# A change to a kernel

A Trainium2 kernel in Tile. Each change is traced through the code before it is run; then its result is given, and at the end why.

## The inputs

From the reference program:

~~~python
D_MODEL = 2048
BATCH = 1
SEQ = 256
DEPTH = 2
N_MIXERS = 2
N_GDN_LAYERS = (DEPTH + 1) // 2
N_DSA_LAYERS = DEPTH // 2
GDN_QK_HEADS = 16
GDN_V_HEADS = 32
GDN_DK = 128
GDN_DV = 128
GDN_CONV = 4
GDN_CHUNK = 64
GDN_QK_W = GDN_QK_HEADS * GDN_DK
GDN_V_W = GDN_V_HEADS * GDN_DV
GDN_IN_W = 2 * GDN_QK_W + 2 * GDN_V_W + 2 * GDN_V_HEADS
DSA_HEADS = 16
DSA_KV_HEADS = 4
DSA_GROUP = DSA_HEADS // DSA_KV_HEADS
DSA_DH = 128
IDX_HEADS = 16
IDX_DIM = 128
TOPK_MAX = 256
Q_BLOCK = 128
DSA_IN_W = DSA_HEADS * DSA_DH + 2 * DSA_KV_HEADS * DSA_DH + IDX_HEADS * IDX_DIM + IDX_DIM + IDX_HEADS
N_BUCKETS = 32
MAX_DISTANCE = 128
D_FF = 5120
FFN_CONV = 3
PLE_DIM = 256
DN_ALPHA = (2.0 * DEPTH) ** 0.25
DN_BETA = (8.0 * DEPTH) ** -0.25
LN_EPS = 1e-5
RMS_EPS = 1e-6
kernel_name = "hybrid_gdn_dsa_convglu_deepnorm"
~~~

The reference program's inputs, by name, type and shape:

~~~text
x: float32 [1, 256, 2048]
p: float32 [2, 1, 256, 256]
gdn_w_in: float32 [1, 2048, 12352]
gdn_conv_w: float32 [1, 4, 8192]
gdn_a_log: float32 [1, 32]
gdn_dt_bias: float32 [1, 32]
gdn_norm_g: float32 [1, 128]
gdn_w_o: float32 [1, 4096, 2048]
dsa_w_in: float32 [1, 2048, 5264]
dsa_kidx_ln_g: float32 [1, 128]
dsa_kidx_ln_b: float32 [1, 128]
dsa_w_o: float32 [1, 2048, 2048]
rel_bias: float32 [32, 16]
ln1_g: float32 [2, 2048]
ln1_b: float32 [2, 2048]
ffn_w_gate: float32 [2, 2048, 5120]
ffn_w_up: float32 [2, 2048, 5120]
ffn_conv_w: float32 [2, 3, 5120]
ffn_w_down: float32 [2, 5120, 2048]
ln2_g: float32 [2, 2048]
ln2_b: float32 [2, 2048]
ple_w_proj: float32 [2, 256, 2048]
ple_w_gate: float32 [2, 2048, 2048]
~~~

## The kernel

This version passes the check below. Parts that the changes do not touch are left out, as marked.

~~~python
import math
from contextlib import ExitStack
import numpy as np
import concourse.bass as bass
from concourse import mybir
F32 = mybir.dt.float32
F32R = mybir.dt.float32r
I32 = mybir.dt.int32
AF = mybir.ActivationFunctionType
ALU = mybir.AluOpType
PSUM = bass.MemoryType.PSUM
DRAM = bass.MemoryType.DRAM
P = 128
S = 256
D = 2048
KT = D // P
D_FF = 5120
ALPHA = 4.0 ** 0.25
LN_EPS = 1e-5
RMS_EPS = 1e-6
BIG = 3.0e38
SENT = -3.4e38
NR = 383
W_AHEAD = 1000
C_IDENT, C_TRI, C_QMIN, C_CMIN, C_CAUSAL, C_XINIT = 0, 128, 256, 384, 512, 640
B_ROWS, B_COLS, B_LEFT = 43, 12, 22
B_FROM = (0, 42, 85, P)
N_CONST = C_XINIT + B_COLS * B_ROWS
def constants():
# ... lines 30 to 44 left out
    return c, (np.arange(32)[:, None] == b[None, :]).astype(np.float32)
def bcast(ap, n, axis):
    dims = [list(x) for x in ap.ap]
    dims.insert(axis, [0, n])
    return bass.AP(tensor=ap.tensor, offset=ap.offset, ap=dims)
class Trunk:
    def __init__(self, nc, tc, ctx, t):
        self.low_last = False
        self.nc, self.tc, self.t = nc, tc, t
        pool = lambda **k: ctx.enter_context(tc.tile_pool(**k))
# ... lines 55 to 62 left out
        self.dr = pool(name="dr", bufs=2, space=DRAM)
        self.ident = self.const.tile([P, P], F32, tag="ident", name="ident")
        nc.sync.dma_start(out=self.ident, in_=t["cst"][:, C_IDENT:C_IDENT + P])
        cst = self.cst = self.cp.tile([P, C_XINIT - P], F32, tag="cst", name="cst")
# ... lines 67 to 70 left out
        self.xT = self.xtp.tile([P, KT, 2, S], F32R, tag="xT", name="xT")
        self.first, self.ready = (), {}
    def after(self, ins, to, sync=False):
        kind = mybir.DependencyClass.Sync if sync else mybir.DependencyClass.NoSync
        self.tc.add_manual_dep(ins.ins, to.ins.name, mybir.DependencyInfo(kind, mybir.DependencyReason.DATA),
                               reason="order")
    def weights(self, src, rows, nk, *cols, own=None):
# ... lines 78 to 82 left out
        raw = self.wp.tile(shape, F32, tag="raw", name="raw")
# ... lines 84 to 88 left out
        hi, lo = own or (self.hl.tile(shape, F32R, tag=k, name=k) for k in ("hi", "lo"))
        with self.tc.high_priority(offset=W_AHEAD):
# ... lines 91 to 98 left out
    def early(self, *args, own=None):
        src, rows, nk, *cols = args
        self.ready[src.tensor.name, src.offset, rows, tuple(cols)] = self.weights(*args, own=own)
    def gemm_t_steps(self, src, c0, n, x, done, kt=KT):
        nc = self.nc
        for c in range(c0, c0 + n, 256):
            w = min(256, c0 + n - c)
            nt = [(o, min(P, w - o)) for o in range(0, w, P)]
            ps = [self.mm.tile([P, 512], F32, tag="mm", name="mm_ps") for _ in nt]
            nk = 1024 // w
            for k0 in range(0, kt, nk):
# ... lines 110 to 125 left out
                if k0 + nk < kt:
                    yield
            for (o, m), q in zip(nt, ps):
                done((c - c0 + o) // P, q[:m, :])
            yield
    def gemm_steps(self, src, c0, n, x, kt, done, also=(), end=1, held=None, pin=False):
        nc = self.nc
        cols = ((c0, n), *also)
        n = sum(m for _, m in cols)
        ps = [self.mm.tile([P, 512], F32, tag="mm", name="b_ps") for _ in range(2)]
        nk = min(1 << (1024 // n).bit_length() - 1, kt)
        starts = list(range(0, kt, nk))
        for group in [[k0] for k0 in starts[:-end]] + [starts[-end:]]:
            last = group[-1] == starts[-1]
            parts = []
            for k0 in group:
                m = min(nk, kt - k0)
                hi, lo = self.weights(src, k0 * P, m, *cols)
                parts += [(k0 + k, hi[:, k, :], lo[:, k, :]) for k in range(m)]
            if last and held is not None:
                held()
            behind = self.last if last and (pin or held is not None) else None
            for halves in ((0,), (1,)) if last else (range(2),):
                for k, hi, lo in parts:
                    for a in halves:
                        xh, xl = (x(k)[:, j, a * P:(a + 1) * P] for j in range(2))
                        ins = nc.tensor.matmul(ps[a][:, :n], xh, hi, start=k == 0, stop=False)
                        if behind is not None:
                            self.after(ins, behind)
                        self.before = nc.tensor.matmul(ps[a][:, :n], xl, hi, start=False, stop=False)
                for k, hi, lo in parts:
                    for a in halves:
                        self.last = nc.tensor.matmul(ps[a][:, :n], x(k)[:, 0, a * P:(a + 1) * P], lo,
                                                     start=False, stop=k == kt - 1)
                if last:
                    done(a, ps[a][:, :n])
            yield
    def parted(self, pool, name, n):
        a = self.big.tile([P, 32, 2, S], F32R, tag="big", name=name + "A")
        b = pool.tile([P, n - 32, 2, S], F32R, tag=name + "B", name=name + "B") if n > 32 else None
        return lambda k: a[:, k] if k < 32 else b[:, k - 32]
    @staticmethod
    def go_(*steps):
        steps = list(steps)
        while steps:
            steps = [g for g in steps if next(g, steps) is not steps]
    def gemm_t(self, *args):
        self.go_(self.gemm_t_steps(*args))
    def gemm(self, *args, **how):
        self.go_(self.gemm_steps(*args, **how))
    def fold(self, pool, out, ps):
        nc = self.nc
        m = ps.shape[0]
        t = pool.tile([P, S], F32, tag="fold", name="fold", bufs=2)
        nc.scalar.activation(t[:m], ps[:, S:], AF.Copy)
        nc.vector.tensor_tensor(out, ps[:, :S], t[:m], op=ALU.add)
    def split(self, hi, lo, src):
        return (self.nc.scalar.activation(hi, src, AF.Copy),
                self.nc.vector.tensor_tensor(lo, src, hi.bitcast(F32), op=ALU.subtract))
    def to_xT(self, xT, x, a, k0, to=None):
        ps = self.sp.tile([P, 4, P], F32, tag="sp", name="t_ps")
        for k in range(4):
            self.turned = self.nc.tensor.transpose(ps[:, k], x[:, k * P:(k + 1) * P], self.ident)
            if to is not None:
                self.after(self.turned, to)
        return self.split(xT[:, k0:k0 + 4, 0, a * P:(a + 1) * P], xT[:, k0:k0 + 4, 1, a * P:(a + 1) * P], ps)
    def rows(self, pool, src, n, tag, bufs=1, start=None):
        r = pool.tile([P, n], F32, tag=tag, name=tag, bufs=bufs)
        ins = self.nc.gpsimd.dma_start(out=r, in_=bass.AP(tensor=src.tensor, offset=src.offset, ap=[[0, P], [1, n]]))
        if start is not None:
            self.after(ins, start, sync=True)
        return r
    def columns(self, pool, srcs, tag):
        nc = self.nc
        n = sum(x.shape[0] for x in srcs)
        r = pool.tile([n, P], F32, tag=tag + "_r", name=tag + "_r")
        o = 0
        for x in srcs:
            nc.gpsimd.dma_start(out=r[o:o + x.shape[0]], in_=x)
            o += x.shape[0]
        ps = self.sp.tile([P, n], F32, tag="sp", name="col_ps")
        nc.tensor.transpose(ps, r, self.ident[:n, :n])
        c = pool.tile([P, n], F32, tag=tag, name=tag)
        nc.vector.tensor_copy(c, ps)
        return c
    def residual(self, xb, ps, st):
        self.nc.vector.scalar_tensor_tensor(xb, xb, ALPHA, ps, op0=ALU.mult, op1=ALU.add)
        self.nc.vector.bn_stats(st, xb)
    def moments(self, pool, st, eps):
        nc = self.nc
        mv = pool.tile([P, 2], F32, tag="mv", name="mv", bufs=4)
        nc.vector.bn_aggr(mv, st)
        nc.vector.tensor_scalar(mv[:, 1:2], mv[:, 1:2], eps, None, op0=ALU.add)
        return mv[:, 0:1], self.rsqrt(pool, mv[:, 1:2], 1)
    def rsqrt(self, pool, z, n):
        nc = self.nc
        y = pool.tile([P, n], F32, tag=f"rs{n}", name=f"rs{n}", bufs=4)
        t = pool.tile([P, n], F32, tag=f"rt{n}", name=f"rt{n}", bufs=2)
# ... lines 224 to 232 left out
    def scale_of(self, pool, st, a):
        nc = self.nc
        mv = pool.tile([P, 2], F32, tag="lmv", name="lmv", bufs=2)
        w = pool.tile([P, 4], F32, tag="lw", name="lw", bufs=2)
# ... lines 237 to 248 left out
    def layer_norm(self, pool, g, b, gb, copies):
        nc, x, xT = self.nc, self.x, self.xT
        (_, r0, nm0), (m1, r1, _) = self.scales
        with self.tc.high_priority():
            parts, lows, pieces = [], [], []
            for k0, n in ((0, 2), (2, 2), (4, 4), (8, 4), (12, 4)):
                x0 = x[:, 0, k0 * P:(k0 + n) * P]
                pieces.append(nc.scalar.activation(x0, x0, AF.Identity, scale=r0, bias=nm0))
            for k0 in range(0, KT, 2):
                n = 2 if k0 < 4 else 0 if k0 % 4 else 4
                if n:
                    x1 = x[:, 1, k0 * P:(k0 + n) * P]
                    ins = nc.vector.tensor_scalar(x1, x1, m1, r1, op0=ALU.subtract, op1=ALU.mult)
                    if k0 >= 4:
                        self.after(pieces[k0 // 4 + 1], parts[k0 // 4 - 1])
                        self.after(ins, lows[k0 // 4 - 1])
                ps = self.sp.tile([P, 2, S], F32, tag="bk" if k0 % 4 else "sp", name="n_ps")
# ... lines 266 to 270 left out
                xb = pool.tile([P, 2, S], F32, tag="xb", name="xb", bufs=2)
                for k in range(2):
                    gk, bk = gb[:, k0 + k:k0 + k + 1], gb[:, KT + k0 + k:KT + k0 + k + 1]
                    if k0 or not k:
                        ins = nc.scalar.activation(xb[:, k], ps[:, k], AF.Identity, scale=gk, bias=bk)
                        if k0 < 4 and not k:
                            self.after(copies[k0 // 2], ins)
                    else:
                        nc.vector.tensor_scalar(xb[:, k], ps[:, k], gk, bk, op0=ALU.mult, op1=ALU.add)
                parts.append(ins)
                for k in range(2) if not k0 else (slice(0, 2),):
                    hi, lo = (xT[:, k0:k0 + 2, j][:, k] for j in range(2))
                    nc.vector.tensor_copy(hi, xb[:, k])
                    low = nc.vector.tensor_tensor(lo, xb[:, k], hi.bitcast(F32), op=ALU.subtract)
                lows.append(low)
                if k0 == 2:
                    for y, to in zip(self.split_by, (ins, low)):
                        self.after(y, to)
        def affine(pool, nb, start, bufs=1):
            cs = slice(nb * 512, (nb + 1) * 512)
            gr, br = (self.rows(pool, r[cs], 512, k, bufs, start) for r, k in ((g, "lng"), (b, "lnb")))
            def apply(halves=range(2)):
                for a in halves:
                    nc.vector.tensor_tensor(x[:, a, cs], x[:, a, cs], gr, op=ALU.mult)
                    nc.vector.tensor_tensor(x[:, a, cs], x[:, a, cs], br, op=ALU.add)
            return apply
        return affine
    def gdn_gates(self, pool, w, gk):
        nc, t = self.nc, self.t
        ab, dt, al, gr = w[:64, 0:S], w[:, 256:288], w[:, 288:320], w[:64, 320:448]
        def done(n, ps):
            with self.tc.high_priority():
                self.fold(pool, ab, ps)
# ... lines 304 to 306 left out
        ps = self.sp.tile([P, 2, 64], F32, tag="sp", name="ab_ps")
# ... lines 308 to 325 left out
        self.beta = gk.tile([P, 2, 32], F32, tag="beta", name="beta")
# ... lines 327 to 329 left out
        self.gc = gk.tile([P, 2, 32], F32, tag="gc", name="gc")
        self.ngc = gk.tile([P, 2, 32], F32, tag="ngc", name="ngc")
        self.gout = gk.tile([P, 32], F32, tag="go", name="go")
        g64 = g.rearrange("p a h -> p (a h)")
        pc = self.sp.tile([P, 256], F32, tag="sp", name="gc_ps")
        nc.tensor.matmul(pc[:, 0:64], self.tri, g64, start=True, stop=True)
        ones = pool.tile([P, P], F32, tag="y0", name="ones")
        nc.gpsimd.memset(ones, 1.0)
        nc.tensor.matmul(pc[:, 64:96], ones, g[:, 0], start=True, stop=True)
        nc.tensor.matmul(pc[:64, 128:256], g64, self.tri, start=True, stop=True)
# ... lines 340 to 343 left out
        self.grow = self.dr.tile([64, P], F32, tag="grow", name="grow", bufs=1)
        nc.gpsimd.dma_start(out=self.grow, in_=gr)
    def gdn(self, ahead):
        nc, tc, t = self.nc, self.tc, self.t
        oT = self.oT = self.big.tile([P, 32, 2, S], F32R, tag="big", name="oT")
        with tc.tile_pool(name="gk", bufs=1) as gk, tc.tile_pool(name="gw", bufs=1) as pool:
            cw = gk.tile([P, 4, 64], F32, tag="cw", name="cw")
            ng = gk.tile([P, 1], F32, tag="ng", name="ng")
            xs = [pool.tile([P, 2, 512], F32, tag=k, name="x_in", bufs=2 if k == "zs" else 1)
                  for k in ("v", "vt", "zs", "u")]
            cr = pool.tile([64, 4, P], F32, tag="y", name="cr", bufs=2)
            w = pool.tile([P, 1024], F32, tag="L", name="gates", bufs=2)
            def load(nb, to=None):
                for a in range(2):
                    nc.sync.dma_start(out=xs[nb][:, a], in_=t["x"][a * P:(a + 1) * P, nb * 512:(nb + 1) * 512])
                for a in range(2):
                    self.halves = self.to_xT(self.xT, xs[nb][:, a], a, nb * 4, to)
                later = {0: [(w[:, 256 + 32 * i:288 + 32 * i], bass.AP(tensor=t[k].tensor, offset=t[k].offset,
                                                                       ap=[[0, P], [1, 32]]))
                             for i, k in enumerate(("gdn_dt_bias", "gdn_a_log"))],
                         1: [(cr, t["gdn_conv_w"].rearrange("k (n c) -> n k c", c=P)), (self.cst, t["cst"][:, P:C_XINIT]),
                             (ng, t["gdn_norm_g"].rearrange("(p o) -> p o", o=1))]}.get(nb, ())
                for out, src in later:
                    self.after(nc.gpsimd.dma_start(out=out, in_=src), self.turned, sync=True)
            def taps(to):
                nc.gpsimd.tensor_scalar(ng, ng, 0.5, None, op0=ALU.mult)
                ps = self.sp.tile([P, 4, 64], F32, tag="sp", name="cw_ps")
                for k in range(4):
                    self.after(nc.tensor.transpose(ps[:, k], cr[:, k], self.ident[:64, :64]), to)
                nc.vector.tensor_copy(cw, ps)
            self.gdn_groups(pool, gk, cw, ng, oT, load, taps, self.gdn_gates(pool, w, gk), ahead)
    def gdn_groups(self, pool, gk, cw, ng, oT, load, taps, gates, ahead):
        nc, t = self.nc, self.t
        w_in = t["gdn_w_in"]
        pm = pool.tile([P, 8, P], F32, tag="pm", name="pm")
        nc.gpsimd.memset(pm, 0.0)
        lds = [pool.tile([P, k, n], F32, tag=f"ld{n}", name="ld")
               for k, n in ((B_ROWS, B_LEFT), (B_ROWS - B_LEFT, B_ROWS - B_LEFT))]
        for ld in lds:
            nc.gpsimd.memset(ld, 0.0)
        W = pool.tile([P, 2, 4, P], F32, tag="W", name="W")
        nc.gpsimd.memset(W, 0.0)
        pads = [pool.tile([P, 3 + S], F32, tag=f"pd{i}", name=f"pd{i}") for i in range(2)]
        for pd in pads:
            nc.gpsimd.memset(pd[:, 0:3], 0.0)
        h4 = range(4)
        five = lambda ap: ap.rearrange("p (j r) t -> p j r t", r=2)
        def conv(n0, out):
            def done(n, ps):
                pd = pads[n % 2]
                self.fold(pool, pd[:, 3:], ps)
                ac = pool.tile([P, S], F32, tag="ac", name="ac", bufs=2)
                w = cw[:, :, n0 + n]
                nc.scalar.activation(ac, pd[:, 3:], AF.Identity, scale=w[:, 3:4])
                for k in (2, 1, 0):
                    nc.vector.scalar_tensor_tensor(ac, pd[:, k:k + S], w[:, k:k + 1], ac, op0=ALU.mult, op1=ALU.add)
                o = out(n)
                nc.scalar.activation(o, ac, AF.Tanh, scale=0.5)
                nc.vector.scalar_tensor_tensor(o, o, 1.0, ac, op0=ALU.add, op1=ALU.mult)
            return done
        def decays(s):
            g = s["g"]
            dm = s["qd"] = pool.tile([P, 2, 4, P], F32, tag="qd", name="qd", bufs=2)
            nc.sync.dma_start(out=dm, in_=bass.AP(tensor=self.grow.tensor, offset=self.grow.offset + 4 * g * P,
                                                    ap=[[0, P], [32 * P, 2], [1, 4 * P]]))
            L = s["L"] = pool.tile([P, 2, 4, P], F32, tag="L", name="L", bufs=2)
            for a in range(2):
                for h in h4:
                    nc.scalar.activation(L[:, a, h], dm[:, a, h], AF.Relu, bias=self.ngc[:, a, 4 * g + h:4 * g + h + 1])
                nc.scalar.activation(L[:, a], L[:, a], AF.Exp, scale=-1.0)
        def cross(s):
            n21 = s["n21"] = pool.tile([P, 4, P], F32, tag="n21", name="n21", bufs=2)
            for h in h4:
                nc.scalar.activation(n21[:, h], s["qd"][:, 1, h], AF.Exp, bias=self.gout[:, 4 * s["g"] + h:4 * s["g"] + h + 1])
            nc.vector.tensor_tensor(five(n21), bcast(s["gram"][0][:, :, P:S], 2, 2), five(n21), op=ALU.mult)
        def causal(s):
            g, dm = s["g"], s["qd"]
            do = s["qo"] = pool.tile([P, 4, P], F32, tag="qo", name="qo")
            for h in h4:
                nc.scalar.activation(do[:, h], dm[:, 1, h], AF.Exp, bias=self.gout[:, 4 * g + h:4 * g + h + 1])
            for a in range(2):
                for h in h4:
                    gc = self.gc[:, a, 4 * g + h:4 * g + h + 1]
                    nc.vector.scalar_tensor_tensor(dm[:, a, h], dm[:, a, h], gc, self.qmin, op0=ALU.subtract, op1=ALU.min)
                nc.scalar.activation(dm[:, a], dm[:, a], AF.Exp)
            sq = s["sq"] = pool.tile([P, 2, S], F32, tag="y0", name="sq")
            nc.scalar.activation(sq, s["q"], AF.Square)
        def keys(g, rest=()):
            s = {"g": g}
            q = s["q"] = pool.tile([P, 2, S], F32, tag="q", name="q")
            k = s["k"] = pool.tile([P, 2, S], F32, tag="k", name="k")
            steps = (self.gemm_t_steps(w_in, 2048 + 256 * g, 256, self.xT, conv(16 + 2 * g, lambda n: k[:, n])),
                     self.gemm_t_steps(w_in, 256 * g, 256, self.xT, conv(2 * g, lambda n: q[:, n])))
            if not g:
                for nb in range(4):
                    load(nb, self.tail if nb else None)
                    if nb:
                        next(steps[1])
                    if nb == 3:
                        taps(self.tail)
                    self.first = self.halves
                    next(steps[0])
                next(steps[1])
                next(gates)
            for i, x in enumerate(steps):
                for j, _ in enumerate(x):
                    if i and rest:
                        rest.pop(0)()
            return s
        def gram(k, y):
            p1 = self.sp.tile([P, 2, S], F32, tag="sp", name="g1_ps")
            p2 = self.sp.tile([P, 2, P], F32, tag="sp", name="g2_ps")
            for j in range(2):
                nc.tensor.matmul(p1[:, j], k[:, j, 0:P], y[:, j], start=True, stop=True)
                nc.tensor.matmul(p2[:, j], k[:, j, P:S], y[:, j, P:S], start=True, stop=True)
            return p1, p2
        def sums(s):
            g = s["g"]
            small = lambda tag, *shape: pool.tile([P, *shape], F32, tag=tag, name=tag, bufs=2)
            ss, ik = small("ss", 4), pool.tile([P, 4], F32, tag="ik", name="ik")
            s["gram"] = gram(s["k"], s["k"])
            for a, ps in enumerate(s["gram"]):
                for h in range(2):
                    d = pool.tile([P, P], F32, tag="sqs", name="dg")
# ... lines 468 to 472 left out
            nc.vector.tensor_tensor(ik, rk, rk, op=ALU.mult)
            jar = lambda ap: bcast(ap.rearrange("p (j a) -> p a j", a=2), 2, 3)
            beta = self.beta[:, :, 4 * g:4 * g + 4].rearrange("p a (j r) -> p a j r", r=2)
            nc.vector.tensor_tensor(c, beta, jar(ik), op=ALU.mult)
# ... lines 477 to 479 left out
        def blocks(s):
            g, c, L = (s[x] for x in ("g", "c", "L"))
            p1, p2 = s["gram"]
            for a, ps in enumerate((p1, p2)):
                for h in h4:
                    nc.vector.scalar_tensor_tensor(L[:, a, h], ps[:, h // 2, 0:P], c[:, a, h // 2, h % 2:h % 2 + 1],
                                                   L[:, a, h], op0=ALU.mult, op1=ALU.mult)
            nl = B_ROWS - B_LEFT
            parts = []
            for k, n, o, tall, tag in ((B_ROWS, B_LEFT, 0, 48, "ld"), (nl, nl, B_LEFT, 32, "ldr")):
                lead = B_FROM[2] + o + tall - P
                lt = self.dr.tile([8, 3, lead + tall, n], F32, tag="lt" + tag, name="lt")
                for b, r in enumerate(B_FROM[:3]):
                    c = r + o
                    r0 = min(c, P - tall)
                    at = lead - c + r0
                    nc.sync.dma_start(out=lt[:, b, at:at + tall].rearrange("q i j -> i q j"),
                                      in_=L[r0:r0 + tall, :, :, c:c + n].rearrange("p a h j -> p (a h) j"))
                parts.append((lt, (lead + tall) * n, lead * n, k * n))
            for ld, (lt, step, at, m) in zip(lds, parts):
                for e in h4:
                    nc.sync.dma_start(out=ld[32 * e:32 * e + 24], in_=bass.AP(tensor=lt.tensor, offset=lt.offset + at,
                                                                              ap=[[step, 24], [1, m]]))
        def mixes(s):
            q, k, dm = (s[x] for x in ("q", "k", "qd"))
            p1, p2 = gram(k, q)
            for a, ps in enumerate((p1, p2)):
                nc.vector.tensor_tensor(five(dm[:, a]), bcast(ps[:, :, 0:P], 2, 2), five(dm[:, a]), op=ALU.mult)
            nc.vector.tensor_tensor(five(s["qo"]), bcast(p1[:, :, P:S], 2, 2), five(s["qo"]), op=ALU.mult)
        def squares(s):
            pss = self.sp.tile([P, 4], F32, tag="sp", name="ss_ps")
            for h in range(2):
                for a in range(2):
                    nc.tensor.matmul(pss[:, 2 * h + a:][:, 0:1], s["sq"][:, h, a * P:(a + 1) * P],
                                     self.tri[:, P - 1:P], start=True, stop=True)
            wq = s["wq"] = pool.tile([P, 2, 2], F32, tag="wq", name="wq", bufs=2)
            nc.vector.tensor_scalar(wq.rearrange("p h a -> p (h a)"), pss, 4 * RMS_EPS, RMS_EPS * 128.0,
                                    op0=ALU.add, op1=ALU.mult)
        def substitute(s):
            ld, right = lds
            xi = pool.tile([P, B_COLS, B_ROWS], F32, tag="xi", name="xi")
            nc.gpsimd.dma_start(out=xi, in_=t["cst"][:, C_XINIT:])
            for i in range(B_ROWS - 1):
                w, m = B_ROWS - 1 - i, i // 4 + 1
                col = ld[:, i + 1:, i] if i < B_LEFT else right[:, i + 1 - B_LEFT:, i - B_LEFT]
                tmp = pool.tile([P, 132], F32, tag="xt", name="xt")[:, :m * w].rearrange("p (c j) -> p c j", c=m)
                nc.gpsimd.tensor_tensor(tmp, bcast(col, m, 1), xi[:, :m, i:i + 1].to_broadcast([P, m, w]), op=ALU.mult)
                nc.gpsimd.tensor_tensor(xi[:, :m, i + 1:], xi[:, :m, i + 1:], tmp, op=ALU.subtract)
            tt = s["tt"] = self.dr.tile([32, B_COLS, 4, B_ROWS], F32, tag="tt", name="tt")
            for e in range(4):
                nc.gpsimd.dma_start(out=tt[:, :, e], in_=xi[32 * e:32 * e + 32])
        def mul(lhs, rhs, ps=None, start=None):
            ps = ps if ps is not None else self.sp.tile([P, 4, P], F32, tag="bk", name="s_ps")
            for h in h4:
                ins = nc.tensor.matmul(ps[:, h], lhs[:, h], rhs[:, h], start=True, stop=True)
                if start is not None and not h:
                    self.after(ins, start, sync=True)
            return ps
        def inverses(s):
            tt, rows = s["tt"], 4 * B_COLS
            for b, r in enumerate(B_FROM[:3]):
                r0, w = min(r, P - rows), B_FROM[b + 1] - r
                nc.gpsimd.dma_start(out=pm[r0:r0 + rows, :, r:r + w],
                                    in_=bass.AP(tensor=tt.tensor, offset=tt.offset + (b * rows - r + r0) * B_ROWS,
                                                ap=[[B_ROWS, rows], [3 * rows * B_ROWS, 8], [1, w]]))
            r1, r2 = B_FROM[1:3]
            for a in range(2):
                ps = self.sp.tile([P, 4, P - r1], F32, tag="bk", name="w_ps")
                mul(s["L"][:, a], pm[:, 4 * a:4 * a + 4, r1:], ps)
                for r, n in ((r1, r2 - r1), (r2, P - r2)):
                    nc.scalar.activation(W[:r, a, :, r:r + n], ps[:r, :, r - r1:r - r1 + n], AF.Copy)
        def begin(s):
            g = s["g"]
            v = pool.tile([P, 4, S], F32, tag="v", name="v")
            if "v" in s:
                return s["v"]
            s["v"] = self.gemm_t_steps(w_in, 4096 + 512 * g, 512, self.xT, conv(32 + 4 * g, lambda n: v[:, n])), v
            return s["v"]
        def values(s):
            g = s["g"]
            steps, v = begin(s)
            if not g:
                next(steps)
                next(gates, None)
                next(steps)
                next(steps)
                front(s)
                causal(s)
                substitute(s)
            else:
                causal(s)
                if g > 1:
                    for _ in range(3):
                        next(steps)
                mixes(s)
                next(steps)
                squares(s)
            self.go_(steps)
            vt = s["vt"] = pool.tile([P, 2, 4, P], F32, tag="vt", name="vt")
            def turn(a):
                ps = self.sp.tile([P, 4, P], F32, tag="sp", name="v_ps")
                for h in h4:
                    nc.tensor.transpose(ps[:, h], v[:, h, a * P:(a + 1) * P], self.ident)
                for h in h4:
                    nc.scalar.activation(vt[:, a, h], ps[:, h], AF.Identity, scale=s["sv"][:, a, h // 2, h % 2:h % 2 + 1])
            return [lambda: turn(0), lambda: turn(1)]
        def zgate(s, rest, behind=None):
            zs = s["zs"] = pool.tile([P, 2, 512], F32, tag="zs", name="zs", bufs=2)
            def done(a, ps):
                nc.scalar.activation(zs[:, a], ps, AF.Tanh, scale=0.5)
                nc.vector.scalar_tensor_tensor(zs[:, a], zs[:, a], 1.0, ps, op0=ALU.add, op1=ALU.mult)
            for j, _ in enumerate(self.gemm_steps(w_in, 8192 + 512 * s["g"], 512, lambda k: self.xT[:, k], KT, done)):
                if behind is not None and not j:
                    behind()
                if j > 2 and rest:
                    rest.pop(0)()
        def solve(s):
            vt = s["vt"]
            u = s["u"] = pool.tile([P, 2, 4, P], F32, tag="u", name="u")
            for a in range(2):
                rhs = vt[:, a]
                if a:
                    ps = mul(s["n21"], u[:, 0])
                    for h in h4:
                        ins = nc.vector.scalar_tensor_tensor(rhs[:, h], ps[:, h], s["nc1"][:, h:h + 1], rhs[:, h],
                                                             op0=ALU.mult, op1=ALU.add)
                y0 = pool.tile([P, 4, P], F32, tag="y0", name="y0")
                nc.scalar.activation(y0, mul(pm[:, 4 * a:4 * a + 4], rhs, start=ins if a else None), AF.Copy)
                y = y0
                for i in range(2):
                    ps = mul(W[:, a], y)
                    y = u[:, a] if i else pool.tile([P, 4, P], F32, tag="y", name="y", bufs=2)
                    nc.vector.tensor_tensor(y, y0, ps, op=ALU.subtract)
        def outputs(s):
            g, u = s["g"], s["u"]
            ss = pool.tile([P, 2, 2, 2], F32, tag="oss", name="oss", bufs=2)
            f = pool.tile([P, 2, 2, 2], F32, tag="of", name="of", bufs=2)
            parts = []
            for a in range(2):
                ps = self.sp.tile([P, 4, P], F32, tag="bk", name="o_ps")
# ... lines 620 to 623 left out
                sq = pool.tile([P, P], F32, tag="sqs", name="sqs")
                for h in h4:
                    nc.scalar.activation(sq, ps[:, h], AF.Square, accum_out=ss[:, a, h // 2, h % 2:h % 2 + 1])
                nc.vector.scalar_tensor_tensor(f[:, a], ss[:, a], 1.0 / 128, bcast(s["wq"][:, :, a], 2, 2),
                                               op0=ALU.mult, op1=ALU.add)
                parts.append(ps)
            fa = self.rsqrt(pool, f.rearrange("p a j r -> p (a j r)"), 8)
            def gate(a):
                ot = pool.tile([P, 4, P], F32, tag="y", name="ot", bufs=2)
                for h in h4:
                    ins = nc.vector.scalar_tensor_tensor(ot[:, h], parts[a][:, h], fa[:, 4 * a + h:4 * a + h + 1],
                                                         s["zs"][:, a, h * P:(h + 1) * P], op0=ALU.mult, op1=ALU.mult)
                def turn():
                    ps = self.sp.tile([P, 4, P], F32, tag="bk", name="ot_ps")
                    for h in h4:
                        t = nc.tensor.transpose(ps[:, h], ot[:, h], self.ident)
                        if not h:
                            self.after(t, ins, sync=True)
                    hi = oT[:, 4 * g:4 * g + 4, 0, a * P:(a + 1) * P]
                    lo = oT[:, 4 * g:4 * g + 4, 1, a * P:(a + 1) * P]
                    nc.scalar.activation(hi, ps, AF.Identity, scale=ng)
                    nc.vector.scalar_tensor_tensor(lo, ps, ng, hi.bitcast(F32), op0=ALU.mult, op1=ALU.subtract)
                return turn
            return [gate(a) for a in range(2)]
        def front(s):
            with self.tc.high_priority() if not s["g"] else ExitStack():
                decays(s)
                sums(s)
                blocks(s)
            cross(s)
        n, rest = keys(0), []
        for g in range(8):
            s = n
            rest += values(s)
            if not g:
                rest[:0] = [lambda: mixes(s), lambda: squares(s)]
                zgate(s, rest)
            if g < 7:
                n = keys(g + 1, rest)
                zgate(n, [], (lambda: front(n)) if g else None)
                if not g:
                    front(n)
                    for _, _ in zip(range(7), begin(n)[0]):
                        pass
            else:
                ahead(rest)
            inverses(s)
            if g < 7:
                substitute(n)
            solve(s)
            rest = outputs(s)
        for turn in rest:
            turn()
    BLOCKS = ((0, 512), (512, 512), (1024, 512), (1536, 512))
    def project_steps(self, src, h, kt, i, **how):
        c, n = self.BLOCKS[i]
        def done(a, ps):
            self.residual(self.x[:, a, c:c + n], ps, self.st[:, a, i])
            if how:
                self.scales.append(self.scale_of(self.norm, self.st, a))
        return self.gemm_steps(src, c, n, h, kt, done, **how)
    def project(self, pool, src, h, kt, g, b, prepare, lead, side=1, begun=None):
        blocks = self.BLOCKS
        self.st = pool.tile([P, 2, len(blocks), 6], F32, tag="st", name="st")
        self.norm, self.scales = pool, []
        steps = lambda i, **how: self.project_steps(src, h, kt, i, **how)
# ... lines 690 to 695 left out
        def held():
            for x in lead:
                self.early(*x)
        last = steps(len(blocks) - 1, end=2, held=held)
        for _ in range(kt // 2 - 2):
            next(last)
        with self.tc.high_priority():
            self.go_(last)
# ... lines 704 to 708 left out
    def ffn(self, i, affine):
        nc, tc, t = self.nc, self.tc, self.t
        with tc.tile_pool(name="hp", bufs=1) as hp, tc.tile_pool(name="fp", bufs=1) as pool:
            NF = D_FF // P
# ... lines 713 to 715 left out
            pads = [pool.tile([P, 2 + S], F32, tag=f"fpd{i}", name=f"fpd{i}") for i in range(2)]
            for pd in pads:
                nc.gpsimd.memset(pd[:, 0:2], 0.0)
            def gate(n, ps):
                pd = pads[n % 2]
                self.fold(pool, pd[:, 2:], ps)
                ac = gates[n] = pool.tile([P, S], F32, tag="fac", name="fac", bufs=3)
                nc.scalar.activation(ac, pd[:, 2:], AF.Identity, scale=cw[:, 2, n:n + 1])
                for k in (1, 0):
                    nc.vector.scalar_tensor_tensor(ac, pd[:, k:k + S], cw[:, k, n:n + 1], ac,
                                                   op0=ALU.mult, op1=ALU.add)
                self.mark = nc.scalar.activation(ac, ac, AF.Silu)
            def up(n, ps):
                h = pool.tile([P, S], F32, tag="fh", name="fh", bufs=2)
                self.fold(pool, h, ps)
                nc.vector.tensor_tensor(h, h, gates[n], op=ALU.mult)
                self.split(hT(n)[:, 0], hT(n)[:, 1], h)
            distances = self.distances(pool) if not i else iter(())
            for n in range(0, NF, 2):
# ... lines 735 to 741 left out
                if n % 4 == 0:
                    next(distances, None)
                if n in (6, 14, 22, 30):
                    affine(pool, n // 8, self.mark)()
            return self.project(pool, t["ffn_w_down"][i], hT, NF, t["ln2_g"][i], t["ln2_b"][i], lambda: self.fill,
                                [(t["ple_w_gate"][i], 0, 2, (c, 512)) for c in (0, 512)])
    def lead(self, i):
        return [(self.t[k][i], 0, 4, (0, 256)) for k in ("ffn_w_gate", "ffn_w_up")]
    def prepare(self, i, pool):
# ... lines 751 to 753 left out
        pw = self.pw = pool.tile([P, 2, D], F32, tag="pw", name="pw")
        pt = pw[:, 0, D - 512:].rearrange("p (a d) -> p a d", a=2)
        nc.gpsimd.dma_start(out=pt, in_=t["p"][i, 0].rearrange("(a q) d -> q a d", q=P))
        pT = pool.tile([P, 2, 2, S], F32R, tag="pT", name="pT")
        ps = self.sp.tile([P, 2, 2, P], F32, tag="sp", name="p_ps")
# ... lines 759 to 763 left out
        def fetch():
            for j in range(2):
                own = [self.xT[:, k:k + 2].rearrange("p k a s -> p k (a s)") for k in (8 + 4 * j, 10 + 4 * j)]
                self.early(t["ple_w_proj"][i], 0, 2, (left[j] * 512, 512), own=own)
        def fill():
            ins = []
            for _ in range(2):
                nb = left.pop(0)
                self.gemm(t["ple_w_proj"][i], nb * 512, 512, lambda k: pT[:, k], 2, lambda a, ps: ins.append(
                    nc.scalar.activation(pw[:, a, nb * 512:(nb + 1) * 512], ps, AF.Copy)), pin=True)
            return ins
        self.fill = fetch, fill
        return self.fill
    def ple(self, i, affine, xT=None, out=None):
        nc, tc, t, x = self.nc, self.tc, self.t, self.x
        rest = []
        def turn():
            if rest:
                rest.pop(0)()
        with tc.tile_pool(name="pp", bufs=1) as pool:
            def done(nb):
                cs = slice(nb * 512, (nb + 1) * 512)
                def f(a, ps):
                    s = pool.tile([P, 512], F32, tag="sg", name="sg", bufs=2)
                    nc.scalar.activation(s, ps, AF.Sigmoid)
                    nc.vector.tensor_tensor(s, s, self.pw[:, a, cs], op=ALU.mult)
                    nc.vector.tensor_tensor(x[:, a, cs], x[:, a, cs], s, op=ALU.add)
                    if out is not None:
                        nc.sync.dma_start(out=out[0, a * P:(a + 1) * P, cs], in_=x[:, a, cs])
                    if xT is not None:
                        rest.append(lambda: self.to_xT(xT, x[:, a, cs], a, nb * 4))
                return f
            steps = [self.gemm_steps(t["ple_w_gate"][i], nb * 512, 512, lambda k: self.xT[:, k], KT, done(nb))
                     for nb in range(4)]
            loaded = []
            load = lambda j: loaded.append(affine(pool, j, self.last, 2))
            for j in range(7):
                for a, g in enumerate(steps[:2]):
                    next(g)
                    if j in (3, 5):
                        loaded[0]((a,))
# ... lines 805 to 810 left out
            for i, g in enumerate(steps[2:]):
                for j, _ in enumerate(g):
                    if 0 < j < 7:
                        turn()
                    if not i and j in (1, 2, 4, 5):
                        loaded[0]((1 - j % 2 if j < 4 else j % 2,))
                    if not i and j in (2, 5):
                        loaded.pop(0)
                    if not i and not j:
                        load(3)
        return turn
    def distances(self, pool):
        nc, t = self.nc, self.t
        rb = pool.tile([32, 16], F32, tag="rb", name="rb")
        nc.gpsimd.dma_start(out=rb, in_=t["rel_bias"])
        oh = pool.tile([32, NR], F32, tag="xb", name="oh", bufs=2)
        nc.gpsimd.dma_start(out=oh, in_=t["onehot"])
        yield
        ps = self.sp.tile([16, NR], F32, tag="sp", name="f_ps")
        nc.tensor.matmul(ps, rb, oh, start=True, stop=True)
        fs = pool.tile([16, NR], F32, tag="xb", name="fs", bufs=2)
        nc.vector.tensor_copy(fs, ps)
        fd = self.dr.tile([16, NR], F32, tag="fd", name="fd", bufs=1)
        nc.gpsimd.dma_start(out=fd, in_=fs)
        R = 16 * NR
        fx = self.fx = self.dr.tile([P, R + 1], F32, tag="fx", name="fx", bufs=1)
        for o in range(0, R, R // 8):
            yield
            ins = nc.gpsimd.dma_start(out=fx[:, o:o + R // 8], in_=bass.AP(tensor=fd.tensor, offset=fd.offset + o,
                                                                           ap=[[0, P], [1, R // 8]]))
            self.after(ins, self.mark, sync=True)
    def dsa(self, pool, xT, oT, rest):
        nc, tc, t = self.nc, self.tc, self.t
        w_in = t["dsa_w_in"]
        span = (P, S)
        g, b = self.rows(pool, t["dsa_kidx_ln_g"], P, "kg"), self.rows(pool, t["dsa_kidx_ln_b"], P, "kb")
        wi = pool.tile([P, 2, 16], F32, tag="wi", name="wi")
        kiT = pool.tile([P, S], F32, tag="kiT", name="kiT")
        ki = pool.tile([P, 2, P + 16], F32, tag="ki", name="ki")
        v = pool.tile([P, 2, 512], F32, tag="vv", name="vv")
        NI, NV = P + 16, 184
        def keys_values(a, ps):
            nc.scalar.activation(ki[:, a], ps[:, :NI], AF.Copy)
            nc.scalar.activation(v[:, a, :NV], ps[:, NI:], AF.Copy)
        def keys():
            mv = pool.tile([P, 2, 2], F32, tag="kmv", name="kmv")
            z = pool.tile([P, 2], F32, tag="kz", name="kz")
            for a in range(2):
                st = pool.tile([P, 6], F32, tag="kst", name="kst", bufs=2)
                nc.vector.bn_stats(st, ki[:, a, :P])
                nc.vector.bn_aggr(mv[:, a], st)
            nc.vector.tensor_scalar(z, mv[:, :, 1], LN_EPS, None, op0=ALU.add)
            r = self.rsqrt(pool, z, 2)
            for a in range(2):
                y = ki[:, a, :P]
                nc.vector.scalar_tensor_tensor(y, y, mv[:, a, 0:1], g, op0=ALU.subtract, op1=ALU.mult)
                nc.vector.scalar_tensor_tensor(y, y, r[:, a:a + 1], b, op0=ALU.mult, op1=ALU.add)
            nc.vector.tensor_scalar(wi, ki[:, :, P:], 1.0 / (4.0 * math.sqrt(128.0)), None, op0=ALU.mult)
        def turn():
            pt = self.sp.tile([P, 2, P], F32, tag="sp", name="ki_ps")
            for a in range(2):
                nc.tensor.transpose(pt[:, a], ki[:, a, :P], self.ident)
            nc.vector.tensor_copy(kiT, pt.rearrange("p a s -> p (a s)"))
        sc = [pool.tile([P, span[a]], F32, tag=f"sc{a}", name=f"sc{a}") for a in range(2)]
        first, due = [], []
        def spaced(steps):
            for j, _ in enumerate(steps):
                for x in due:
                    x[0] -= 1
                while due and due[0][0] < 0:
                    due.pop(0)[1]()
        def at_once():
            while due:
                due.pop(0)[1]()
        def index(h, ps):
            qi = pool.tile([P, S], F32, tag="qi", name="qi", bufs=2)
            self.fold(pool, qi, ps)
            if h > 1:
                due.append([2, lambda: score(h, qi)])
            else:
                first.append(qi)
        def score(h, qi):
            p2 = self.sp.tile([P, 3 * P], F32, tag="sp", name="sc_ps")
            parts = (p2[:, 0:P], p2[:, P:])
            for a in range(2):
                self.after(nc.tensor.matmul(parts[a], qi[:, a * P:(a + 1) * P], kiT[:, :span[a]],
                                            start=True, stop=True), self.tail)
            rl = pool.tile([P, 3 * P], F32, tag="rl", name="rl", bufs=2)
# ... lines 899 to 904 left out
        steps = (self.gemm_steps(w_in, 5120, NI, lambda k: xT[:, k], KT, keys_values, ((2560, NV),)),
                 self.gemm_t_steps(w_in, 3072, 256, xT, index))
        next(steps[1])
        for _ in range(2):
            next(steps[0])
            rest()
        self.go_(*steps)
        fx, R = self.fx, 16 * NR
        bias = [pool.tile([P, 16, span[a]], F32, tag=f"bias{a}", name=f"bias{a}") for a in range(2)]
        def scores(n, ps):
            index(n + 2, ps)
            if n < 8:
                a, h = n // 4, n % 4 * 4
                ins = nc.gpsimd.dma_start(out=bias[a][:, h:h + 4],
                                          in_=bass.AP(tensor=fx.tensor, offset=fx.offset + 255 - P * a + NR * h,
                                                      ap=[[R, P], [NR, 4], [1, span[a]]]))
                self.after(ins, self.mark, sync=True)
        rows = self.gemm_steps(w_in, 2560 + NV, 512 - NV, lambda k: xT[:, k], KT,
# ... lines 923 to 932 left out
        for a in range(2):
            dg = sc[a][:, span[a] - P:]
            nc.vector.tensor_tensor(dg, dg, self.cmin, op=ALU.min)
            for i in range(8):
                m8 = pool.tile([P, 8], F32, tag="m8", name="m8", bufs=2)
# ... lines 938 to 944 left out
        kT = pool.tile([P, 4, S], F32, tag="kT", name="kT")
        self.gemm_t(w_in, 2048, 512, xT, lambda n, ps: self.fold(pool, kT[:, n], ps))
        def attend(h, ps):
            j = h // 4
            q = pool.tile([P, S], F32, tag="qq", name="qq", bufs=2)
            self.fold(pool, q, ps)
            lg = self.sp.tile([P, 3 * P], F32, tag="sp", name="lg_ps")
            pr = pool.tile([P, 3 * P], F32, tag="pr", name="pr", bufs=2)
            sl = (slice(0, P), slice(P, 3 * P))
            sm = pool.tile([P, 4], F32, tag="sm", name="sm", bufs=2)
# ... lines 955 to 964 left out
            pT = pool.tile([P, 3, P], F32, tag="prT", name="prT", bufs=2)
            def turn():
                tp = self.sp.tile([P, 3, P], F32, tag="bk", name="tp_ps")
                for m in range(3):
                    self.after(nc.tensor.transpose(tp[:, m], pr[:, m * P:(m + 1) * P], self.ident), self.tail)
                nc.scalar.activation(pT, tp, AF.Copy)
            def mix():
                po = self.sp.tile([P, S], F32, tag="bk", name="po_ps")
                vs = [v[:, a, j * P:(j + 1) * P] for a in range(2)]
                self.after(nc.tensor.matmul(po[:, 0:P], vs[0], pT[:, 0], start=True, stop=True), self.tail)
                nc.tensor.matmul(po[:, P:], vs[0], pT[:, 1], start=True, stop=False)
                nc.tensor.matmul(po[:, P:], vs[1], pT[:, 2], start=False, stop=True)
                self.split(oT[:, h, 0], oT[:, h, 1], po)
# ... lines 978 to 982 left out
    def run(self, out):
        nc, tc, t = self.nc, self.tc, self.t
        begun = [self.project_steps(t["gdn_w_o"], lambda k: self.oT[:, k], 32, i) for i in range(2)]
        def ahead(rest):
            for j in range(6):
                for g in begun:
                    next(g)
                    if j and rest:
                        rest.pop(0)()
        self.gdn(ahead)
        xp = tc.alloc_tile_pool(name="xp", bufs=1, side="right")
        x = self.x = xp.tile([P, 2, D], F32, tag="x", name="x")
        nc.sync.dma_start(out=x, in_=t["x"].rearrange("(a q) d -> q a d", q=P))
        pp = tc.alloc_tile_pool(name="pw0", bufs=1, side="right")
        with tc.tile_pool(name="l1", bufs=1) as pool:
# ... lines 998 to 1000 left out
        big = self.big.tile([P, 32, 2, S], F32R, tag="big", name="xT2")
        xT, aT = big[:, :16], big[:, 16:]
        rest = self.ple(0, affine, xT=xT)
        pp.release()
        with tc.tile_pool(name="da", bufs=1) as pool:
            self.dsa(pool, xT, aT, rest)
        pp = tc.alloc_tile_pool(name="pw1", bufs=1, side="right")
        with tc.tile_pool(name="l1", bufs=1) as pool:
# ... lines 1009 to 1014 left out
_SQUEEZE = ("x", "gdn_w_in", "gdn_conv_w", "gdn_a_log", "gdn_dt_bias", "gdn_norm_g", "gdn_w_o",
            "dsa_w_in", "dsa_kidx_ln_g", "dsa_kidx_ln_b", "dsa_w_o")
_KEEP = ("p", "rel_bias", "ln1_g", "ln1_b", "ln2_g", "ln2_b", "ffn_w_gate", "ffn_w_up", "ffn_conv_w",
         "ffn_w_down", "ple_w_proj", "ple_w_gate")
def kernel(**inputs):
# ... lines 1020 to 1029 left out
    for n, a in host.items():
        arrays[f"in_{n}"] = a
        t[n] = nc.dram_tensor(f"in_{n}", a.shape, mybir.dt.from_np(a.dtype), kind="ExternalInput").ap()
    out = nc.dram_tensor("out_0", (1, S, D), F32, kind="ExternalOutput").ap()
# ... lines 1034 to 1038 left out
~~~

## The check

Each version is built for the chip and then run in the instruction-level simulator with its race detector on. The run must end, and the outputs must be finite and agree with the reference within bounds. A version can fail by a data race, a semaphore race, a deadlock, NaN or inf, wrong values, a read of memory that it has not written, or a refusal by the build. The simulator fills memory that was never written with NaN and refuses most reads of bytes that still belong to an earlier tile. Tile gives a tile its slot at its first write; tiles of one tag take their slots in the order in which the code first writes them, while other ready work may be reordered; a deadlock over slots is found when the kernel is built.

## Change 1, to the kernel above

~~~diff
--- before.py
+++ after.py
@@ -418,6 +418,8 @@
             nc.vector.tensor_tensor(five(n21), bcast(s["gram"][0][:, :, P:S], 2, 2), five(n21), op=ALU.mult)
         def causal(s):
             g, dm = s["g"], s["qd"]
+            sq = s["sq"] = pool.tile([P, 2, S], F32, tag="y0", name="sq")
+            nc.scalar.activation(sq, s["q"], AF.Square)
             do = s["qo"] = pool.tile([P, 4, P], F32, tag="qo", name="qo")
             for h in h4:
                 nc.scalar.activation(do[:, h], dm[:, 1, h], AF.Exp, bias=self.gout[:, 4 * g + h:4 * g + h + 1])
@@ -426,8 +428,6 @@
                     gc = self.gc[:, a, 4 * g + h:4 * g + h + 1]
                     nc.vector.scalar_tensor_tensor(dm[:, a, h], dm[:, a, h], gc, self.qmin, op0=ALU.subtract, op1=ALU.min)
                 nc.scalar.activation(dm[:, a], dm[:, a], AF.Exp)
-            sq = s["sq"] = pool.tile([P, 2, S], F32, tag="y0", name="sq")
-            nc.scalar.activation(sq, s["q"], AF.Square)
         def keys(g, rest=()):
             s = {"g": g}
             q = s["q"] = pool.tile([P, 2, S], F32, tag="q", name="q")
@@ -488,18 +488,18 @@
             parts = []
             for k, n, o, tall, tag in ((B_ROWS, B_LEFT, 0, 48, "ld"), (nl, nl, B_LEFT, 32, "ldr")):
                 lead = B_FROM[2] + o + tall - P
-                lt = self.dr.tile([8, 3, lead + tall, n], F32, tag="lt" + tag, name="lt")
+                lt = self.dr.tile([32, lead + tall, n], F32, tag="lt" + tag, name="lt")
                 for b, r in enumerate(B_FROM[:3]):
                     c = r + o
                     r0 = min(c, P - tall)
                     at = lead - c + r0
-                    nc.sync.dma_start(out=lt[:, b, at:at + tall].rearrange("q i j -> i q j"),
+                    nc.sync.dma_start(out=lt[8 * b:8 * b + 8, at:at + tall].rearrange("q i j -> i q j"),
                                       in_=L[r0:r0 + tall, :, :, c:c + n].rearrange("p a h j -> p (a h) j"))
                 parts.append((lt, (lead + tall) * n, lead * n, k * n))
             for ld, (lt, step, at, m) in zip(lds, parts):
                 for e in h4:
-                    nc.sync.dma_start(out=ld[32 * e:32 * e + 24], in_=bass.AP(tensor=lt.tensor, offset=lt.offset + at,
-                                                                              ap=[[step, 24], [1, m]]))
+                    nc.sync.dma_start(out=ld[32 * e:32 * e + 32], in_=bass.AP(tensor=lt.tensor, offset=lt.offset + at,
+                                                                              ap=[[step, 32], [1, m]]))
         def mixes(s):
             q, k, dm = (s[x] for x in ("q", "k", "qd"))
             p1, p2 = gram(k, q)
@@ -540,8 +540,8 @@
             for b, r in enumerate(B_FROM[:3]):
                 r0, w = min(r, P - rows), B_FROM[b + 1] - r
                 nc.gpsimd.dma_start(out=pm[r0:r0 + rows, :, r:r + w],
-                                    in_=bass.AP(tensor=tt.tensor, offset=tt.offset + (b * rows - r + r0) * B_ROWS,
-                                                ap=[[B_ROWS, rows], [3 * rows * B_ROWS, 8], [1, w]]))
+                                    in_=bass.AP(tensor=tt.tensor, offset=tt.offset + (8 * b * rows - r + r0) * B_ROWS,
+                                                ap=[[B_ROWS, rows], [rows * B_ROWS, 8], [1, w]]))
             r1, r2 = B_FROM[1:3]
             for a in range(2):
                 ps = self.sp.tile([P, 4, P - r1], F32, tag="bk", name="w_ps")
@@ -571,9 +571,9 @@
                 if g > 1:
                     for _ in range(3):
                         next(steps)
+                squares(s)
+                next(steps)
                 mixes(s)
-                next(steps)
-                squares(s)
             self.go_(steps)
             vt = s["vt"] = pool.tile([P, 2, 4, P], F32, tag="vt", name="vt")
             def turn(a):
@@ -591,7 +591,7 @@
             for j, _ in enumerate(self.gemm_steps(w_in, 8192 + 512 * s["g"], 512, lambda k: self.xT[:, k], KT, done)):
                 if behind is not None and not j:
                     behind()
-                if j > 2 and rest:
+                if j > 3 and rest:
                     rest.pop(0)()
         def solve(s):
             vt = s["vt"]
@@ -656,7 +656,7 @@
             s = n
             rest += values(s)
             if not g:
-                rest[:0] = [lambda: mixes(s), lambda: squares(s)]
+                rest[:0] = [lambda: squares(s), lambda: mixes(s)]
                 zgate(s, rest)
             if g < 7:
                 n = keys(g + 1, rest)
~~~

### Trace

1. The diff, hunk by hunk.
- `causal`: the `sq` tile (tag `y0`) and its Square move from the end to the start.
- `blocks`: `lt` changes from `[8, 3, lead + tall, n]` to `[32, lead + tall, n]`. Writes go to `lt[8 * b:8 * b + 8, ...]`, and reads fill `ld[32 * e:32 * e + 32]` with pattern `[[step, 32], [1, m]]`.
- `inverses`: the source in `tt` starts at entry `8 * b`, with entry stride `rows * B_ROWS`.
- `values`, g > 0: the order becomes `squares`, `next(steps)`, `mixes`.
- `zgate`: pops when `j > 3`, formerly `j > 2`.
- Main loop, g = 0: `squares` is queued ahead of `mixes`.

2. Does the earlier `sq` meet another owner of tag `y0`? Other printed users are `ones` in the gates, written earlier, and `y0` in `solve`, written later. Nothing of that tag lies between the old and the new place inside `causal`. The Square reads `s["q"]`, filled by `keys` before `values` runs. `dm` and `qo` do not touch `q`. `squares(s)` reads `s["sq"]` after `causal` has set it: in `values` `causal(s)` is first for g > 0, and for g = 0 the call is queued after `values` returns. This is only a reorder on ScalarE.

3. `blocks`, the row arithmetic. First part: k = 43, n = 22, o = 0, tall = 48, so lead = 85 + 48 - 128 = 5, and an entry has 53 rows of 22.
- b = 0: c = 0, r0 = 0, at = 5, rows 5..52 of entries 0..7.
- b = 1: c = 42, r0 = 42, at = 5, rows 5..52 of entries 8..15.
- b = 2: c = 85, r0 = 80, at = 0, rows 0..47 of entries 16..23.

The read takes 43 * 22 elements from row 5, i.e. rows 5..47. All of these are written for entries 0..23.
Second part: k = n = 21, o = 22, tall = 32, lead = 11, 43 rows per entry. b = 0: c = 22, r0 = 22, at = 11. b = 1: c = 64, r0 = 64, at = 11. b = 2: c = 107, r0 = 96, at = 0, rows 0..31. The read takes rows 11..31, written for entries 0..23.

4. Are entries 24..31 of `lt` written? The loop is `for b, r in enumerate(B_FROM[:3])`, so b stops at 2 and the last slice is `lt[16:24]`. No printed line writes `lt[24:32]`, and `lt` is a local name created in this loop, so no left-out part can reach it under that name. The source pattern is now `ap=[[step, 32], [1, m]]` with step = 53 * 22 = 1166: entry 24 starts at element 24 * 1166 + 110 = 28094. The tile holds 32 * 1166 = 37312 elements, so the access is inside the tile, but eight of its rows are unwritten bytes. The previous form read exactly 24 entries of a 24-entry tile and left `ld` partitions 24..31 of each quadrant at the memset zero.

5. Could an earlier owner have left finite data there? The tile is in `self.dr`, `bufs=2`, under tags `ltld` and `ltldr`, used here only. For g = 0 its bytes are new. In g = 2, too, the same 24 entries are written and the same 8 not. Tile orders the DMA behind the three writes, yet no write covers the bytes; waiting cannot help. The first such read is in `front(s)` for g = 0, `e = 0`.

6. Where would the NaNs go if the DMA went through? They land in `ld` and `right` partitions 24..31, 56..63, 88..95 and 120..127. `substitute` multiplies over all 128 partitions, `nc.gpsimd.tensor_tensor(tmp, bcast(col, m, 1), ...)`, so `tmp` and `xi` hold NaN there. They are copied by `nc.gpsimd.dma_start(out=tt[:, :, e], in_=xi[32 * e:32 * e + 32])` to entries 24..31 of `tt`.

7. Does `inverses` pick up those entries? rows = 88. b = 0: r0 = 0, entries 0..7. b = 1: r = 42, r0 = 40, start at row 8 * 88 - 2, so two rows of each preceding entry (7..14), then the entry. b = 2: r = 85, r0 = 40, start 45 rows before entry 16, reaching at most entry 23. Entries 24..31 are never used. The borrowed rows are columns 86..87, or 43..87, of the preceding entry. `m = i // 4 + 1` is at most 11, so columns 44..87 keep their initial constant, and column 43 starts from the left-out constant. Borrowing from a neighbour has the same shape in both layouts, so entry `8 * b + q` agrees between `lt`, `ld`, `tt` and `pm`. The output therefore could stay finite; the fault is the read itself and NaN along the way.

8. `zgate` with `j > 3`: does the g = 0 queue still drain? Width 512 gives nk = 1 << (2).bit_length() - 1 = 2, eight starts and eight yields, j = 0..7. Pops happen at j = 4, 5, 6, 7, four in all. `rest` is `squares`, `mixes`, `turn(0)`, `turn(1)`: exactly four. It empties before `keys(1, rest)`, so `vt` is ready for `solve`, and the `v` slot is freed before `begin(n)`.

9. `squares` before `mixes`: `squares` writes `wq` from `sq` and `tri`, and `mixes` writes `dm` and `qo` from `k`, `q`. Neither reads the other's output. `mixes` after `next(steps)` still precedes `solve` and `outputs`. The PSUM `sp` tiles of both are read by VectorE at once within their helper, so no slot is held across. For g = 1, seven of the eight steps of `begin` were taken, and `next(steps)` takes the eighth, so no StopIteration occurs.

10. Weighing. The widened read takes eight `lt` entries that no instruction writes, in the first group, on every schedule. It comes before `substitute`, where NaN would first be computed with, and before any output. The forecast is a refused read of never-written memory; if the DMA were let through, NaN on the way would be the next symptom. The other hunks close.

Verdict before the run: it reads memory that it has not written, or goes out of bounds (chance of passing: 6 in 100).

### Result

The version produced NaN or inf.

~~~text
NonfiniteError: lt_623 has 7568 nan elements, 25%
~~~

## Trying a fix

Step 4 found it. The count is that of the read view of tag `ltld`: 8 * 43 * 22 = 7568 NaN elements among 32 * 43 * 22 = 30272, 25%. The repair has to limit both parts' reads to the 24 written entries; the memset zeros in `ld` already serve the rest.

~~~diff
--- before.py
+++ after.py
@@ -499,6 +499,6 @@
             for ld, (lt, step, at, m) in zip(lds, parts):
                 for e in h4:
-                    nc.sync.dma_start(out=ld[32 * e:32 * e + 32], in_=bass.AP(tensor=lt.tensor, offset=lt.offset + at,
-                                                                              ap=[[step, 32], [1, m]]))
+                    nc.sync.dma_start(out=ld[32 * e:32 * e + 24], in_=bass.AP(tensor=lt.tensor, offset=lt.offset + at,
+                                                                              ap=[[step, 24], [1, m]]))
         def mixes(s):
             q, k, dm = (s[x] for x in ("q", "k", "qd"))
~~~

Entries 0..23 are written over every row that is read, and `ld` keeps zeros in partitions 24..31 of each quadrant, so `xi` and `tt` stay finite there. The block-major order `8 * b + q` and the moved calls remain, and no tile grows. The risk left is a fault hidden behind the first read: a wrong entry in `inverses`, or an order of `squares` and `mixes` that a left-out slot count forbids. Both traced clean. Chance of passing: 92 in 100.

The patched version passed the check.

The run confirms that 24-entry reads remove the NaN and that the block-major version passes; the patched version was not run on a chip. It cures the fault and gives up the change's 32-partition fill, leaving entries 24 to 31 of `lt` unused. Zeroing these before the wider read would be another repair. For `inverses`, "Both traced clean" leans on step 7's 88 rows, but `4 * B_COLS` is 48. The reorders were not tested alone.

## Why change 1 failed

A read is defined only where some instruction has written, and being inside the tile is not enough. The rule is the check's: it fills never-written memory with NaN. Before the change a 24-entry tile and a 24-entry read protected these lines.

A chip would likely be spared (not run): the stray values stay in partitions 24 to 31 of each quadrant, `substitute` is elementwise per partition, and `inverses` reads `tt` no further than entry 23.

The trace in hindsight. The forecast was right about the faulty access, but not about how it is reported. Step 4 decided it: "No printed line writes `lt[24:32]`".

Step 10 is false in "The forecast is a refused read of never-written memory": the first report is a non-finite one, on `lt` itself. Step 7 is false in "rows = 88": `B_COLS` is 12, so `rows` is 48. Then `r0` is 42 for b = 1, which borrows no rows, and 80 for b = 2, which starts 5 rows before entry 16 and borrows columns 43 to 47 of each preceding entry. An entry has no columns past 47, so those that keep their initial constant are 44 to 47. Its conclusion holds all the same: entries 24 to 31 never reach `pm`. The patched version keeps the reordered `squares` and the `j > 3` pops and passes, so steps 8 and 9 are borne out for the whole, though neither hunk was run alone.

To carry over. When a transfer is widened to a rounder row count, list which rows the unchanged writing loop fills, and multiply the unfilled rows by the window read. NaN-filled scratch then fails the check even if nothing downstream uses those rows.
